# A change to a kernel

A Trainium2 kernel in raw Bass for eight cores. Each change is traced through the code before it is run; then its result is given, and at the end why.

## The inputs

From the reference program:

~~~python
D_MODEL = 2048
BATCH = 8
SEQ = 4096
DEPTH = 2
DEC_BATCH = 16
DEC_SEQ = 64
PAST_LEN = 2048
CHUNK = 64
C_CONV = D_MODEL // 2
C_RET = D_MODEL // 2
D_MIX = C_CONV + C_RET
N_RET_HEADS = 8
RET_HEAD_DIM = C_RET // N_RET_HEADS
CONV_WIDTH = 31
CONV_STATE = CONV_WIDTH - 1
D_IN = 3 * C_CONV + 4 * C_RET
ROPE_BASE = 10000.0
EPS = 1e-6
kernel_name = "hybrid_conformer_conv_retention_stream_step"
def setup_inputs(seed: int = 0) -> dict:
    key = jax.random.key(seed)
    ks = jax.random.split(key, 14)
    f32 = jnp.float32
    nrm = lambda k, s: jax.random.normal(k, s, dtype=f32)
    return {
        "x_prompt": nrm(ks[0], (BATCH, SEQ, D_MODEL)),
        "x_sample": nrm(ks[1], (DEC_BATCH, DEC_SEQ, D_MODEL)),
        "cache_conv": nrm(ks[2], (DEPTH, DEC_BATCH, CONV_STATE, C_CONV)) * 0.5,
        "state_ret": nrm(ks[3], (DEPTH, DEC_BATCH, N_RET_HEADS, RET_HEAD_DIM, RET_HEAD_DIM)),
        "norm_pre": 1.0 + 0.01 * nrm(ks[4], (DEPTH, D_MODEL)),
        "w_in": nrm(ks[5], (DEPTH, D_MODEL, D_IN)) * D_MODEL ** -0.5,
        "conv_w": nrm(ks[6], (DEPTH, CONV_WIDTH, C_CONV)) * CONV_WIDTH ** -0.5,
        "conv_b": 0.01 * nrm(ks[7], (DEPTH, C_CONV)),
        "conv_ln_w": 1.0 + 0.01 * nrm(ks[8], (DEPTH, C_CONV)),
        "conv_ln_b": 0.01 * nrm(ks[9], (DEPTH, C_CONV)),
        "w_pw": nrm(ks[10], (DEPTH, C_CONV, C_CONV)) * C_CONV ** -0.5,
        "ret_gn_w": 1.0 + 0.01 * nrm(ks[11], (DEPTH, C_RET)),
        "w_out": nrm(ks[12], (DEPTH, D_MIX, D_MODEL)) * D_MIX ** -0.5,
        "norm_post": 1.0 + 0.01 * nrm(ks[13], (DEPTH, D_MODEL)),
    }
~~~

## The kernel

This version passes the check below. Parts that the changes do not touch are left out, as marked.

~~~python
import numpy as np
from contextlib import ExitStack
import concourse.bass as bass
import concourse.mybir as mybir
from concourse.bass_utils import run_bass_kernel_spmd
F32 = mybir.dt.float32
BF16 = mybir.dt.bfloat16
I32 = mybir.dt.int32
AF = mybir.ActivationFunctionType
ALU = mybir.AluOpType
AX = mybir.AxisListType
D = 2048
C = 1024
H = 8
HD = 128
CW = 31
CS = 30
SEQ = 4096
DS = 64
PAST = 2048
EPS = 1e-6
NSMP = 2 * DS
NTOK = SEQ + NSMP
NT = 384
NSUB = NT // 128
NTILE = NTOK // NT
NSLAB = 38
SLABW = 4096
NSLOT = 12
HS = 31
NA = 8
NJ = 4
SEG = HS + DS
UD = 4352
U4S = 7424
U4W = 2 * SEG + HS + NT - NSMP - 24
P_NPRE = 0
P_CB = 16
P_LNW = 24
P_LNB = 32
P_GNW = 40
NPV = 48
K_OD1 = 0
K_OD2 = 8
K_ODEC = 16
K_KD128 = 24
K_KD64 = 32
K_NH = 40
K_IDF = 48
K_ONES = 176
NK = 304
GAM = [1.0 - 2.0 ** (-5.0 - h) for h in range(H)]
GRAN = 256
HT0 = NSLOT * 8192
X0 = HT0 + 2 * 12288
X_TH = X0
X_UB = X0 + 3072
X_U4 = X0 + 6144
X_WC = X_U4 + 4 * U4S
X_CF = X_WC + 16384
X_SQ = X_CF + 12288
X_ACC = X_SQ + 3072
X_LN = X_ACC + 3072
X_AC = X_LN + 4 * 1536
X_U32 = X_AC + 6144
ARB = X_U32 + 2048
R_VT = X0
R_RS = X0 + 16384
R_COS = X0 + 24576
R_ROT = X0 + 30720
R_KQ = X0 + 36864
R_MASK = X0 + 46080
R_RP = X0 + 50176
R_SM = X0 + 54272
R_KD = X0 + 57344
R_ON = X0 + 61440
R_RBF = X0 + 65536
R_RV = X0 + 69632
R_OT = X0 + 73728
R_JK = X0 + 76800
G_Y = X0 + 24576
G_Y1 = X0 + 39936
G_SGR = X0 + 36864
G_SGC = X0 + 17408
G_AC = X0 + 58368
G_ON1 = X0 + 70656
G_ON0 = X0 + 77824
O_Y = X0
O_TB = X0 + 24576
O_HTM = X0 + 65536
O_JK = X0 + 77824
WSEQ = []
# ... lines 93 to 99 left out
class Sched:
    def __init__(self):
        self.ops = []
        self.lastw = {}
        self.readers = {}
    def add(self, eng, fn, reads=(), writes=(), dma_sem=None, ndma=0, after=()):
        idx = len(self.ops)
        deps = {}
        for k in reads:
            w = self.lastw.get(k)
            if w is not None:
                deps[w] = True
            if k[0] == "P":
                for r in self.readers.get(k, ()):
                    if self.ops[r]["eng"] != eng:
                        deps.setdefault(r, False)
        for k in writes:
            w = self.lastw.get(k)
            if w is not None:
                deps.setdefault(w, False)
            for r in self.readers.get(k, ()):
                deps.setdefault(r, False)
        for d in after:
            deps.setdefault(d, False)
        for k in writes:
            self.lastw[k] = idx
            self.readers[k] = []
        ws = set(writes)
        for k in reads:
            if k not in ws:
                self.readers.setdefault(k, []).append(idx)
        self.ops.append(dict(eng=eng, fn=fn, deps=deps, dma_sem=dma_sem, ndma=ndma, signal=False))
        return idx
    def emit(self, nc, block, es):
# ... lines 134 to 156 left out
        semh = {s: es.enter_context(nc.semaphore(s)) for s in sorted(semnames)}
# ... lines 158 to 183 left out
        def _(e):
            run("pe", e)
        @block.vector
        def _(e):
            run("dve", e)
        @block.scalar
        def _(e):
            run("act", e)
        @block.gpsimd
        def _(e):
            run("pool", e)
        @block.sync
        def _(e):
            run("sp", e)
class Tile:
    def __init__(self, n):
        self.n = n
        self.first = n == 0
        self.last = n == NTILE - 1
        if n == 0:
            self.chunks = [(0, DS, "s0"), (DS, DS, "s1"), (128, 128, "p"), (256, 128, "p")]
            self.tails = [DS, 2 * DS]
        else:
            self.chunks = [(128 * s, 128, "p") for s in range(NSUB)]
            self.tails = [NT] if self.last else []
def gran(lo, n):
    return [("S", i) for i in range(lo // GRAN, (lo + n - 1) // GRAN + 1)]
def build_program():
    nc = bass.Bass("TRN2", target_bir_lowering=False)
    def din(name, shape, dt=F32):
        return nc.dram_tensor(name, list(shape), dt, kind="ExternalInput").ap()
    def dout(name, shape):
        return nc.dram_tensor(name, list(shape), F32, kind="ExternalOutput").ap()
    def dint(name, shape, dt):
        return nc.dram_tensor(name, list(shape), dt, kind="Internal").ap()
# ... lines 219 to 232 left out
    hT0d = dint("hT0d", [2, 128, 16 * NT], BF16)
# ... lines 234 to 243 left out
    S = Sched()
    with ExitStack() as es:
        def sb(name, shape, dt):
            return es.enter_context(nc.sbuf_tensor(name, list(shape), dt))
# ... lines 248 to 253 left out
        bank = [es.enter_context(nc.psum_tensor(f"bk{i}", [128, 512], F32)) for i in range(8)]
        def v32(off, n):
            return arena[:, off // 4:off // 4 + n]
        def v16(off, n):
            return arena[:, off // 4:off // 4 + n // 2].bitcast(BF16)
# ... lines 259 to 263 left out
        def kws(i):
            return gran(8192 * i, 8192)
        HTO = [HT0, HT0 + 12288]
        hTb = [v16(o, 16 * NT).rearrange("p (k t) -> p k t", k=16) for o in HTO]
        def khT(i):
            return gran(HTO[i], 12288)
        def khTs(i, s, half=None):
            rng = range(16) if half is None else range(8 * half, 8 * half + 8)
            return [k for kc in rng for k in gran(HTO[i] + kc * 768 + s * 256, 256)]
        free = list(range(8))
        def take():
            return free.pop(0)
        def give(b):
            free.append(b)
        def bk(b):
            return ("P", b)
# ... lines 280 to 293 left out
        def stcol(n):
            o = stc[0]
            stc[0] += n
            assert stc[0] <= 192
            return o
        A_SS, A_V, A_R, A_T = [stcol(4) for _ in range(4)]
        G_ = [[stcol(8) for _ in range(8)] for _ in range(2)]
        E_SSQ = stcol(16)
        E_SS, E_V, E_R, E_T = [stcol(4) for _ in range(4)]
        chains = []
        def tick():
            for c in list(chains):
                try:
                    next(c)
                except StopIteration:
                    chains.remove(c)
        def drain(c):
            if c in chains:
                for _ in c:
                    pass
                chains.remove(c)
# ... lines 315 to 319 left out
        def pump():
            while wp[0] < len(WSEQ) and released.get(WSEQ[wp[0]][2], False):
# ... lines 322 to 328 left out
                if len(wops) == 1:
                    after = after + xops
                wops.append(S.add("pool", lambda e, l=l, i=i, s=s, src=(wall if direct else wb): [
                    e.dma_start(out=wslot[s], in_=src[l, i])], reads=[] if direct else [("wb", l, i)],
                    writes=kws(s), dma_sem=f"ws{s}", ndma=1, after=after))
# ... lines 334 to 336 left out
        def convert(k=1):
            for _ in range(k):
                if cvn[0] >= len(WSEQ):
                    return
                l, i, _s = WSEQ[cvn[0]]
                cvn[0] += 1
                pes = [j for j in range(len(S.ops) - 1, -1, -1) if S.ops[j]["eng"] == "pe"][:1]
                z = len(cvops) % 2
                cvops.append(S.add("pool", lambda e, l=l, i=i: [e.dma_start(out=wb[l, i], in_=wall[l, i])],
                                   writes=[("wb", l, i)], dma_sem=f"cv{z}", ndma=1, after=pes + cvops[-2:-1] + lasttr[-1:]))
        def rel(*slots):
            for s in slots:
                released[s] = True
            pump()
        def slab(l, i):
            s = cur[(l, i)]
            return wslot[s], kws(s)
        hc = [0]
        def hnext():
            hc[0] += 1
            return (hc[0] - 1) % 2
        def store_h0(l, hb):
            S.add("act", lambda e: [e.dma_start(out=hT0d[l], in_=v16(HTO[hb], 16 * NT))],
                  reads=khT(hb), writes=[("hT0d", l)], dma_sem="hs0", ndma=1)
        def load_h(l, n, hb, plain=True):
            if n == 0 and plain:
                S.add("sp", lambda e: [e.dma_start(out=v16(HTO[hb], 16 * NT), in_=hT0d[l])],
                      reads=[("hT0d", l)], writes=khT(hb), dma_sem=f"hl{hb}", ndma=1)
                return
            lasttr.append(S.add("sp", lambda e: [e.dma_start_transpose(out=hTb[hb], in_=hrow[l, n * NT:(n + 1) * NT, :])],
                  reads=[("hr", l, n, s) for s in range(NSUB)], writes=khT(hb), dma_sem=f"hl{hb}", ndma=1))
        def store_row(l, n, s, src, ks, sem):
            r0 = n * NT + s * 128
            S.add("act", lambda e: [e.dma_start(out=hrow[l, r0:r0 + 128, :], in_=src)], reads=ks,
                  writes=[("hr", l, n, s)], dma_sem=sem, ndma=1)
        def fm_group(l, i, cc, hb):
            w, kw = slab(l, i)
            wv = w.rearrange("p (kc c) -> p kc c", kc=16)
            b = take()
            def f(e):
                r = None
                for kc in range(16):
                    r = e.matmul(bank[b][:, :NT], lhsT=wv[:, kc, cc * 128:(cc + 1) * 128], rhs=hTb[hb][:, kc, :],
                                 start=(kc == 0), stop=(kc == 15))
                return r
            S.add("pe", f, reads=kw + khT(hb), writes=[bk(b)])
            return b
        def rms_small(ss, kss, z):
            va, ra, ta = [st[:, o + z:o + z + 1] for o in (A_V, A_R, A_T)]
            kva, kra, kta = [[("stA", z, q)] for q in range(3)]
            S.add("dve", lambda e: e.tensor_scalar(out=va, in0=ss, scalar1=1.0 / D, scalar2=EPS, op0=ALU.mult,
                                                   op1=ALU.add), reads=kss, writes=kva)
            rsqrt(va, ra, ta, kva, kra, kta)
            return ra, kra
        def a_scale(x, kx, hm, khm, r, kr):
            S.add("dve", lambda e: e.tensor_scalar(out=hm, in0=x, scalar1=r, scalar2=None, op0=ALU.mult),
                  reads=kx + kr, writes=khm)
        def a_tr(l, s, hm, khm, half, hb):
            b = take()
            tv = bank[b][:].bitcast(BF16)
            def tr(e):
                r = None
                for j in range(8):
                    kc = 8 * half + j
                    r = e.transpose(tv[:, j * 128:(j + 1) * 128], hm[:, kc * 128:(kc + 1) * 128], ident)
                return r
# ... lines 403 to 408 left out
            give(b)
        tiles = [Tile(n) for n in range(NTILE)]
        hm0 = [v16(8192 * 3 + 4096 * i, D) for i in range(2)]
        nprb = v32(8192 * 2, D)
        kNPR = gran(8192 * 2, 8192)
        def xo(g):
            return X_CF + 4096 if g == 2 else 8192 * (g if g < 2 else (g - 3) % 2)
        def kxb0(g):
            return gran(xo(g), 8192)
        def khm0(i):
            return gran(8192 * 3 + 4096 * i, 4096)
        def load_x0(g):
            return S.add("act", lambda e: [e.dma_start(out=v32(xo(g), D), in_=xin[128 * g:128 * g + 128, :])],
                         writes=kxb0(g), dma_sem=f"x{g % 4}", ndma=1)
        def stage_a0(n, hb):
            rr = [None] * NSUB
            def sq(k):
                g = 3 * n + k
                ss = st[:, A_SS + k:A_SS + k + 1]
                S.add("act", lambda e: e.activation(out=hm0[g % 2], in_=v32(xo(g), D), func=AF.Square, accum_out=ss),
                      reads=kxb0(g), writes=khm0(g % 2) + [("stS", k)])
                rr[k] = rms_small(ss, [("stS", k)], k)
            def norm(k):
                g = 3 * n + k
                r, kr = rr[k]
                S.add("dve", lambda e: e.scalar_tensor_tensor(
                    out=hm0[g % 2], in0=v32(xo(g), D), scalar=r, in1=nprb, op0=ALU.mult, op1=ALU.mult),
                    reads=kxb0(g) + kr + kNPR, writes=khm0(g % 2))
            def row(k):
                g = 3 * n + k
                if g + 2 < 3 * NTILE:
                    load_x0(g + 2)
                store_row(0, n, k, hm0[g % 2], khm0(g % 2), f"hs{g % 2}")
            sq(0)
            yield
            norm(0)
            sq(1)
            yield
            row(0)
            norm(1)
            yield
            row(1)
            yield
            yield
            sq(2)
            yield
            norm(2)
            yield
            row(2)
            yield
            yield
            yield
            load_h(0, n, hb)
            if n + 1 == NTILE:
                rel(0, 1, 2, 3)
        def stage_a_first(hb):
            hm = [hm0[0], hm0[1], v16(X_U4, D)]
            kh = [khm0(0), khm0(1), gran(X_U4, 4096)]
            for s in range(NSUB):
                S.add("act", lambda e, s=s: e.activation(out=hm[s], in_=v32(xo(s), D), func=AF.Square,
                                                         accum_out=st[:, A_SS + s:A_SS + s + 1]),
# ... lines 470 to 495 left out
        def kTH(i):
            return gran(X_TH + 1536 * i, 1536)
        def kUB(i, k=None):
            return gran(X_UB + 1536 * i, 1536) if k is None else gran(X_UB + 1536 * i + 768 * k, 768)
        def kU4(i):
            return gran(X_U4 + U4S * i, U4S)
        def kWC(c):
            return gran(X_WC + 2048 * c, 2048)
        def kCF(c):
            return gran(X_CF + 1536 * c, 1536)
        def kSQ(i):
            return gran(X_SQ + 1536 * i, 1536)
        def kAC(i):
            return gran(X_ACC + 1536 * i, 1536)
        def kLN(i):
            return gran(X_LN + 1536 * i, 1536)
        def kACT(c):
            return gran(X_AC + 768 * c, 768)
        def kUCT(pc):
            return gran(X_AC + 1024 * pc, 1024)
        def kU32(g):
            return gran(X_U32 + 1024 * g, 1024)
        def u4v(i, w):
            return v16(X_U4 + U4S * i, NJ * 2 * w).rearrange("p (c g w) -> p c g w", c=2, g=NJ)
        cc = [v32(X_CF + 2048 * i, 2 * 8 * HS).rearrange("p (b c w) -> p b c w", b=2, c=8) for i in range(2)]
        def load_cc(l):
            S.add("sp", lambda e: [e.dma_start(out=cc[l], in_=ccT[l])], writes=gran(X_CF + 2048 * l, 2048), dma_sem=f"cc{l}", ndma=1)
        def conv_hist(l):
            W = 2 * SEG + HS
            hh = v16(X_AC, 8 * W).rearrange("p (c w) -> p c w", c=8)
            kk = [k for c in range(8) for k in kACT(c)]
            S.add("dve", lambda e: e.memset(v16(X_AC, 8 * W), 0.0), writes=kk)
            for b in range(2):
                S.add("dve", lambda e, b=b: e.tensor_scalar(
                    out=hh[:, :, SEG * b:SEG * b + HS], in0=cc[l][:, b], scalar1=2.0, scalar2=None, op0=ALU.mult),
                    reads=gran(X_CF + 2048 * l, 2048), writes=kk)
            S.add("sp", lambda e: [e.dma_start(out=ud[l][:, :, 0:W].rearrange("c p w -> p c w"), in_=hh)],
                  reads=kk, writes=[("udh", l)], dma_sem="uh", ndma=1)
        def build_wc(l, cbs):
            for c in cbs:
                S.add("dve", lambda e, c=c: e.tensor_tensor(
                    out=Wc[:, c].rearrange("p g a w -> p (g a) w"),
                    in0=id4.unsqueeze(1).to_broadcast([128, NJ * NA, 32]),
                    in1=cwt[l][:, c * NJ * NA:(c + 1) * NJ * NA].unsqueeze(2).to_broadcast([128, NJ * NA, 32]),
                    op=ALU.mult), reads=[("cb16",), ("cw", l)], writes=kWC(c))
                yield
        def u_out(l, T, p, z):
            n = T.n
            udp = ud[l][2 * p:2 * p + 2].rearrange("k c w -> c k w")
            if T.first:
                S.add("sp", lambda e: [
                    e.dma_start(out=udp[:, :, HS:HS + DS], in_=ub[z][:, :, 0:DS]),
                    e.dma_start(out=udp[:, :, SEG + HS:SEG + HS + DS], in_=ub[z][:, :, DS:2 * DS]),
                    e.dma_start(out=udp[:, :, 2 * SEG + HS:2 * SEG + HS + NT - NSMP],
                                in_=ub[z][:, :, NSMP:NT])],
                    reads=kUB(z) + [("udh", l)], writes=[("ud", l, n, p)], dma_sem=f"uo{z}", ndma=3)
                c0, W = 0, U4W
            else:
                c0, W = 2 * SEG + n * NT - NSMP, NT + NA - 1
                S.add("sp", lambda e: [e.dma_start(out=udp[:, :, c0 + HS:c0 + HS + NT], in_=ub[z])],
                      reads=kUB(z), writes=[("ud", l, n, p)], dma_sem=f"uo{z}", ndma=1)
            for _ in range(1 if T.last else 2):
                yield
            rd = [("ud", l, n, p), ("udh", l)] + ([] if T.first else [("ud", l, n - 1, p)])
            S.add("sp", lambda e: [
                e.dma_start(out=v16(X_U4 + U4S * p, 8 * W)[32 * j:32 * j + 32].rearrange("c (k w) -> c k w", k=8),
                            in_=ud[l][2 * p:2 * p + 2, :, c0 + 8 * j:c0 + 8 * j + W].rearrange(
                                "k (g c) w -> c (k g) w", g=NJ))
                for j in range(NJ)], reads=rd, writes=kU4(p), dma_sem=f"u4{p}", ndma=NJ)
        def conv(l, T, cb):
            P = pv[l]
            p = cb // 2
            W = U4W if T.first else NT + NA - 1
            u4 = u4v(p, W)[:, cb % 2]
            b = take()
            def f(e):
                r = None
                for kind in ((0, 1) if T.first else (2,)):
                    for a in range(NA):
                        for g in range(NJ):
# ... lines 576 to 605 left out
        def ln_chain(l, T):
            P = pv[l]
# ... lines 608 to 633 left out
                                                            op=ALU.add), reads=kCF(c) + kLN(1), writes=kCF(c))
                S.add("act", lambda e, c=c: e.activation(
                    out=actc[:, c, :], in_=cf32[:, c, :], func=AF.Silu, bias=P[:, P_LNB + c:P_LNB + c + 1],
                    scale=P[:, P_LNW + c:P_LNW + c + 1]), reads=kCF(c) + [("pv",)], writes=kACT(c))
                if c % 2:
                    yield
            S.add("sp", lambda e: [e.dma_start(out=acd[l, T.n], in_=v16(X_AC, 8 * NT))],
                  reads=[k for c in range(8) for k in kACT(c)], writes=[("acd", l, T.n)], dma_sem="acs", ndma=1)
        def tails(l, T):
            for g in range(len(T.tails)):
                for pc in range(4):
                    b = take()
                    def f(e, g=g, pc=pc, b=b):
                        e.matmul(bank[b][:32, 0:128], lhsT=u32[g][:, 2 * pc, :], rhs=identf, start=True, stop=True)
                        return e.matmul(bank[b][:32, 128:256], lhsT=u32[g][:, 2 * pc + 1, :], rhs=identf,
                                        start=True, stop=True)
                    S.add("pe", f, reads=kU32(g) + [("kt",)], writes=[bk(b)])
                    S.add("act", lambda e, b=b, pc=pc: e.activation(out=ucT[:, pc * 256:(pc + 1) * 256],
                                                                    in_=bank[b][:32, 0:256], func=AF.Copy, scale=0.5),
                          reads=[bk(b)], writes=kUCT(pc))
                    give(b)
                dst = ncs[l, g] if T.first else ncp[l]
                S.add("sp", lambda e, dst=dst: [e.dma_start(out=dst, in_=ucT[2:32, :])],
                      reads=[k for pc in range(4) for k in kUCT(pc)], writes=[("o_nc", l, T.n, g)],
                      dma_sem="onc", ndma=1)
                for _ in range(4):
                    yield
        def phase1(l, hb):
            for n, T in enumerate(tiles):
                hn = hnext()
                sa = None
                if l == 0 and not T.last:
                    sa = stage_a0(n + 1, hn)
                    if n > 0:
                        chains.append(sa)
                for p in range(4):
                    z = p % 2
                    for q in range(4):
                        gi = 4 * p + q
                        i, cc = 2 * p + q // 2, q % 2
                        cb = 2 * p + cc
                        b = fm_group(l, i, cc, hb)
                        if q < 2:
                            S.add("act", lambda e, b=b, cc=cc: e.activation(out=th[cc], in_=bank[b][:, :NT],
# ... lines 678 to 689 left out
                        if q == 3:
                            uo = u_out(l, T, p, z)
                            next(uo)
                            chains.append(uo)
                        if n > 0 and gi in (2, 4, 6, 8):
                            conv(l, tiles[n - 1], gi - 2)
                            conv(l, tiles[n - 1], gi - 1)
                            if gi == 8:
                                chains.append(ln_chain(l, tiles[n - 1]))
                        if T.last and q % 2:
                            rel(cur[(l, i)])
                        if gi == (4 if n == 0 else 2) and (l == 1 or T.last):
                            if T.last:
                                load_h(l, 0, hn)
                            else:
                                load_h(l, n + 1, hn)
                        if n == 0 and gi == (12 if l else 4):
                            chains.append(build_wc(l, range(0 if l else 6, 8)))
                        if l == 0 and n == 0 and gi == 8:
                            conv_hist(1)
                        if l == 0 and n == 0 and gi == 0:
                            chains.append(sa)
                        if n == 0 and gi == (2 if l else 12):
                            store_h0(l, hb)
                        if 0 < n < NTILE - 1 and (gi == (9 if l else 13) or (l == 1 and gi == 14)):
                            convert()
                        tick()
                if sa is not None:
                    drain(sa)
                if T.first:
                    chains.append(tails(l, T))
                hb = hn
            T = tiles[-1]
            def end():
                for j in range(4):
                    conv(l, T, 2 * j)
                    conv(l, T, 2 * j + 1)
                    yield
                yield from ln_chain(l, T)
                yield from tails(l, T)
            chains.append(end())
            return hb
        vtm = [v16(R_VT + 8192 * i, 4 * C).rearrange("p (c v) -> p c v", c=4) for i in range(2)]
# ... lines 733 to 741 left out
        on = [v16(R_ON + 2048 * i, 1024).rearrange("p (c h d) -> p c h d", c=4, h=2) for i in range(2)]
# ... lines 743 to 747 left out
        def kVT(z, ci, j=None):
            o = R_VT + 8192 * z + 2048 * ci
            return gran(o, 2048) if j is None else gran(o + 1024 * j, 1024)
        def kKQ(i, w, h=None):
            o = R_KQ + 3072 * i + 1536 * w
            return gran(o, 1536) if h is None else gran(o + 768 * h, 768)
        def kRP(h):
            return gran(R_RP + 512 * h, 512)
        def kRS(b, h=None):
            return gran(R_RS + 4096 * b, 4096) if h is None else gran(R_RS + 4096 * b + 512 * h, 512)
        kMASK = gran(R_MASK, 4096)
        def load_cos(n):
            z = n % 2
            S.add("sp", lambda e: [e.dma_start(out=cs[z], in_=cstab[n])], writes=gran(R_COS + 3072 * z, 3072),
                  dma_sem=f"cos{z}", ndma=1)
        def rotary(dst, ki, w, bA, bB, r, n):
            t = rot[r]
            z = n % 2
            kcs = gran(R_COS + 3072 * z, 3072)
            def kr(q):
                return gran(R_ROT + 3072 * r + 768 * q, 768)
            for q, (b, o) in enumerate(((bA, 0), (bA, NT), (bB, NT), (bB, 0))):
                S.add("dve", lambda e, q=q, b=b, o=o: e.tensor_tensor(
                    out=t[q], in0=bank[b][:, :NT], in1=cs[z][:, o:o + NT], op=ALU.mult),
                    reads=[bk(b)] + kcs, writes=kr(q))
            for hh in range(2):
                S.add("dve", lambda e, hh=hh: e.tensor_tensor(
                    out=dst[0:64, hh, :], in0=t[0][64 * hh:64 * hh + 64], in1=t[2][64 * hh:64 * hh + 64],
                    op=ALU.subtract), reads=kr(0) + kr(2), writes=kKQ(ki, w, hh))
                S.add("dve", lambda e, hh=hh: e.tensor_tensor(
                    out=dst[64:128, hh, :], in0=t[1][64 * hh:64 * hh + 64], in1=t[3][64 * hh:64 * hh + 64],
                    op=ALU.add), reads=kr(1) + kr(3), writes=kKQ(ki, w, hh))
        def ret_pair(l, T, p):
# ... lines 781 to 801 left out
            else:
                b = take()
                tv = bank[b][:].bitcast(BF16).rearrange("p (h c d) -> p h c d", h=2, c=4)
                def tr(e):
                    r = None
                    for hh in range(2):
                        for ci, (c0, L, slot) in enumerate(T.chunks):
                            r = e.transpose(tv[:L, hh, ci, :], kTt[:, hh, c0:c0 + L], ident)
                    return r
                S.add("pe", tr, reads=kKQ(ki, 0) + [("cb16",)], writes=[bk(b)])
                for hh in range(2):
                    for lo, hi, L, kc in ((0, 2, 64, K_KD64), (2, 4, 128, K_KD128)):
                        S.add("act", lambda e, hh=hh, lo=lo, hi=hi, L=L, kc=kc: e.activation(
                            out=kd[ix[hh]][:L, lo:hi, :], in_=tv[:L, hh, lo:hi, :], func=AF.Copy,
                            scale=kt[:L, kc + hs[hh]:kc + hs[hh] + 1]), reads=[bk(b), ("kt",)], writes=kKD[hh])
                give(b)
                yield
                yield
            for hh in range(2):
                h = hs[hh]
                b = take()
                def f(e, hh=hh, b=b):
                    r = None
                    for ci, (c0, L, slot) in enumerate(T.chunks):
                        r = e.matmul(bank[b][:L, c0:c0 + L], lhsT=kTt[:, hh, c0:c0 + L], rhs=qTt[:, hh, c0:c0 + L],
                                     start=True, stop=True)
                    return r
                S.add("pe", f, reads=kKQ(ki, 0, hh) + kKQ(ki, 1, hh), writes=[bk(b)])
                for lo, hi, L in (((0, 128, 64), (128, 384, 128)) if T.first else ((0, 384, 128),)):
                    c = (hi - lo) // L
                    S.add("dve", lambda e, hh=hh, h=h, b=b, lo=lo, hi=hi, L=L, c=c: e.tensor_tensor(
                        out=Sm[ix[hh]][:L, lo:hi].rearrange("p (c i) -> p c i", c=c),
                        in0=bank[b][:L, lo:hi].rearrange("p (c i) -> p c i", c=c),
                        in1=mask[:L, h, :L].unsqueeze(1).to_broadcast([L, c, L]), op=ALU.mult),
                        reads=[bk(b)] + kMASK, writes=kSM[hh])
                give(b)
            yield
            if not T.first:
                if not T.last:
                    yield
                for hh in range(2):
                    S.add("act", lambda e, hh=hh: e.activation(
                        out=kd[ix[hh]][:, 0:3, :], in_=ktx[z][:, hh], func=AF.Copy,
                        scale=kt[:, K_KD128 + hs[hh]:K_KD128 + hs[hh] + 1]), reads=kKX + [("kt",)], writes=kKD[hh])
                yield
            for hh in range(2):
                h = hs[hh]
                b = take()
                def f(e, hh=hh, h=h, b=b):
                    r = None
                    for ci, (c0, L, slot) in enumerate(T.chunks):
                        r = e.matmul(bank[b][:, ci * 128:(ci + 1) * 128], lhsT=kd[ix[hh]][:L, ci, :],
                                     rhs=vtm[vz][:L, ci, h * 128:(h + 1) * 128], start=True, stop=True)
                    return r
                S.add("pe", f, reads=kKD[hh] + [k for ci in range(nch) for k in kVT(vz, ci, p // 2)], writes=[bk(b)])
                o = 2 if T.first else 0
                if T.first:
                    for q in range(2):
                        S.add("act", lambda e, hh=hh, h=h, q=q: e.activation(
                            out=Rbf[ix[hh]][:, q, :], in_=Rs[q][:, h, :], func=AF.Copy),
                            reads=kRS(q, h), writes=kRB[hh])
                S.add("act", lambda e, hh=hh, h=h, o=o: e.activation(
                    out=Rbf[ix[hh]][:, o, :], in_=Rp[:, h, :], func=AF.Copy), reads=kRP(h), writes=kRB[hh])
                if T.first:
                    for q in range(2):
                        S.add("dve", lambda e, h=h, q=q, b=b: e.scalar_tensor_tensor(
# ... lines 868 to 871 left out
                for ci in range(o, nch):
                    first, last = ci == o, ci == nch - 1
                    src, ks = (Rp[:, h, :], kRP(h)) if first else (Rv[ix[hh]][:, ci - 1 - o, :], kRV[hh])
                    dst, kd_ = (Rp[:, h, :], kRP(h)) if last else (Rv[ix[hh]][:, ci - o, :], kRV[hh])
                    S.add("dve", lambda e, src=src, dst=dst, b=b, ci=ci, g=g: e.scalar_tensor_tensor(
                        out=dst, in0=src, scalar=g, in1=bank[b][:, ci * 128:(ci + 1) * 128], op0=ALU.mult,
# ... lines 878 to 889 left out
            NB = Q
# ... lines 891 to 895 left out
                def f(e, hh=hh, h=h, b=b):
                    r = None
                    for ci, (c0, L, slot) in enumerate(T.chunks):
                        o = bank[b][:L, ci * 128:(ci + 1) * 128]
                        e.matmul(o, lhsT=Sm[ix[hh]][:L, c0:c0 + L], rhs=vtm[vz][:L, ci, h * 128:(h + 1) * 128],
                                 start=True, stop=False)
                        r = e.matmul(o, lhsT=qTt[:, hh, c0:c0 + L], rhs=Rbf[ix[hh]][:, ci, :], start=False,
                                     stop=True)
                    return r
# ... lines 905 to 919 left out
            def c8(o):
                return st[:, o:o + 8].rearrange("p (h c) -> p h c", h=2)
            def od(o):
                return kt[:, o + hs[0]:o + hs[0] + 2].unsqueeze(2).to_broadcast([128, 2, 4])
            def kg(x):
                return [("g", z, x)]
# ... lines 926 to 942 left out
            yield
            for hh in range(2):
                for ci, (c0, L, slot) in enumerate(T.chunks):
                    x = 4 * hh + ci
                    S.add("act", lambda e, hh=hh, ci=ci, L=L, x=x: e.activation(
                        out=on[z][:L, ci, hh, :], in_=bank[ob[hh]][:L, ci * 128:(ci + 1) * 128], func=AF.Identity,
                        bias=st[:L, NB + x:NB + x + 1], scale=st[:L, A + x:A + x + 1]),
                        reads=[bk(ob[hh])] + kg("a") + kg("q"), writes=kON)
                give(ob[hh])
            yield
            r0 = n * NT
            cols = slice(256 * p, 256 * p + 256)
            segs = (((0, 1, 64, 0), (1, 2, 64, 64), (2, 4, 128, 128)) if T.first else ((0, 3, 128, 0),))
            S.add("sp", lambda e: [e.dma_start(
                out=ond[l, r0 + t0:r0 + t0 + (hi - lo) * L, cols].rearrange("(c t) e -> t c e", c=hi - lo),
                in_=on[z][:L, lo:hi].rearrange("p c h d -> p c (h d)")) for lo, hi, L, t0 in segs],
                reads=kON, writes=[("ond", l, n, p)], dma_sem=f"ot{z}", ndma=len(segs))
            if T.first and p == 3:
                for q in range(2):
                    S.add("sp", lambda e, q=q: [e.dma_start(out=nrs[l, q].rearrange("h d e -> d h e"), in_=Rs[q])],
                          reads=kRS(q), writes=[("o_rs", l, q)], dma_sem=f"ors{q}", ndma=1)
        def phase2(l, hb):
            def vgroup(T, hx, vi):
                nch = len(T.chunks)
                vh, ci = divmod(vi, nch)
                c0, L, slot = T.chunks[ci]
                vz = T.n % 2
                sl = [slab(l, 16 + 2 * vh + k) for k in range(2)]
                wv = [q[0].rearrange("p (kc c) -> p kc c", kc=8) for q in sl]
                b = take()
                def f(e):
                    r = None
                    for kc in range(16):
                        r = e.matmul(bank[b][:L, :], lhsT=hTb[hx][:, kc, c0:c0 + L], rhs=wv[kc // 8][:, kc % 8, :],
                                     start=(kc == 0), stop=(kc == 15))
                    return r
                S.add("pe", f, reads=sl[0][1] + sl[1][1] + khTs(hx, c0 // 128), writes=[bk(b)])
                S.add("act", lambda e: e.activation(
                    out=vtm[vz][:L, ci, vh * 512:(vh + 1) * 512], in_=bank[b][:L, :], func=AF.Copy),
                    reads=[bk(b)], writes=kVT(vz, ci, vh))
                give(b)
                if T.last and ci == nch - 1:
                    rel(cur[(l, 16 + 2 * vh)], cur[(l, 17 + 2 * vh)])
                tick()
            for vi in range(8):
                vgroup(tiles[0], hb, vi)
                if vi == 4:
                    S.add("sp", lambda e: [e.dma_start(out=v32(R_MASK, 1024), in_=masks)], writes=kMASK,
                          dma_sem="mask", ndma=1)
                if vi == 5:
                    load_cos(0)
                if vi == 6:
                    for q in range(2):
                        S.add("sp", lambda e, q=q: [e.dma_start(out=Rs[q], in_=sret[l, q].rearrange("h d e -> d h e"))],
                              writes=kRS(q), dma_sem=f"rs{q}", ndma=1)
            for n, T in enumerate(tiles):
                hn = hnext() if not T.last else hlast
                vi = 0
                for p in range(4):
                    ki = (4 * n + p) % 3
                    for w in range(2):
                        i = 8 + 2 * p + w
                        bA = fm_group(l, i, 0, hb)
                        tick()
                        if p == 0 and w == 0 and not T.last:
                            load_h(l, n + 1, hn)
                        if p == 3 and w == 0 and not T.last:
                            load_cos(n + 1)
                        if not T.last and n > 0 and w == 0 and p in (1, 3):
                            convert()
                        bB = fm_group(l, i, 1, hb)
                        rotary(kq[ki][w], ki, w, bA, bB, w, n)
                        give(bA)
                        give(bB)
                        if n == NTILE - 2 and p == 3 and w == 1:
                            hlast = hnext()
                            load_h(l, 0, hlast)
                        if n == 2 and p == 2 and w == 0:
                            load_on(l, 0)
                        if T.last:
                            rel(cur[(l, i)])
                        if w == 1:
                            if n == 0 and p == 0:
                                S.add("dve", lambda e: e.memset(v32(R_RP, 1024), 0.0), writes=gran(R_RP, 4096))
                            chains.append(ret_pair(l, T, p))
                        tick()
                        if not T.last and (w == 1 or p >= 2):
                            vgroup(tiles[n + 1], hn, vi)
                            vi += 1
                        if T.last:
                            if w == 1 or p >= 1:
                                gr_group(l, 0, vi, hn)
                                vi += 1
                                tick()
                hb = hn
            return hb
        sgc = v16(G_SGC, 8 * NT).rearrange("p (m t) -> p m t", m=8)
        def acoff(n):
            return X0 + 30720 if n == 0 else G_AC + 6144 * (n % 2)
        def acv(n):
            return v16(acoff(n), 8 * NT).rearrange("p (m t) -> p m t", m=8)
        onO = [G_ON0, G_ON1]
        onv = [v16(o, 8 * NT).rearrange("p (m t) -> p m t", m=8) for o in onO]
        def load_on(l, n):
            z = n % 2
            lasttr.append(S.add("sp", lambda e: [e.dma_start_transpose(out=onv[z], in_=ond[l, n * NT:(n + 1) * NT, :])],
                  reads=[("ond", l, n, p) for p in range(4)],
                  writes=gran(onO[z], 6144), dma_sem=f"onl{z}", ndma=1))
        def load_ac(l, n):
            z = n % 2
            S.add("sp", lambda e: [e.dma_start(out=v16(acoff(n), 8 * NT), in_=acd[l, n])],
                  reads=[("acd", l, n)], writes=gran(acoff(n), 6144), dma_sem=f"acl{z}", ndma=1)
        def store_y(l, n, hf):
            z = n % 2
            o = yoff(n, hf)
            S.add("sp", lambda e: [e.dma_start(out=ymd[l, n][:, hf * 8 * NT:(hf + 1) * 8 * NT], in_=v16(o, 8 * NT))],
                  reads=gran(o, 6144), writes=[("ymd", l, n, hf)], dma_sem=f"ys{z}{hf}", ndma=1)
        def yoff(n, hf):
            if n == 0 and hf == 1:
                return X0 + 8192
            return G_Y + 15360 * (n % 2) + 6144 * hf
        def yv(n, hf):
            return v16(yoff(n, hf), 8 * NT).rearrange("p (m t) -> p m t", m=8)
        def gr_group(l, n, c, hb):
            P = pv[l]
            z = n % 2
            b = fm_group(l, 20 + c // 2, c % 2, hb)
            j = (X0 + 14336 if n == 0 else G_SGR) + 768 * (c % 4)
            kj = gran(j, 768)
            S.add("act", lambda e: e.activation(out=v16(j, NT), in_=bank[b][:, :NT], func=AF.Silu), reads=[bk(b)],
                  writes=kj)
            S.add("dve", lambda e: e.scalar_tensor_tensor(
                out=yv(n, 1)[:, c, :], in0=onv[z][:, c, :], scalar=P[:, P_GNW + c:P_GNW + c + 1],
                in1=v16(j, NT), op0=ALU.mult, op1=ALU.mult),
                reads=kj + [("pv",)] + gran(onO[z] + 768 * c, 768), writes=gran(yoff(n, 1) + 768 * c, 768))
            give(b)
# ... lines 1079 to 1120 left out
                        def f(e, wv=wv, mm=mm, b=b, n=n):
                            r = None
                            for kc in range(8):
                                r = e.matmul(bank[b][:, :NT], lhsT=wv[:, kc, mm * 128:(mm + 1) * 128],
                                             rhs=acv(n)[:, kc, :], start=(kc == 0), stop=(kc == 7))
                            return r
# ... lines 1127 to 1144 left out
        def load_ym(l, n):
            z = n % 2
            S.add("sp", lambda e: [e.dma_start(out=v16(O_Y + 12288 * z, 16 * NT), in_=ymd[l, n])],
                  reads=[("ymd", l, n, 0), ("ymd", l, n, 1)], writes=gran(O_Y + 12288 * z, 12288),
                  dma_sem=f"yl{z}", ndma=1)
        def load_wp(l):
            S.add("sp", lambda e: [e.dma_start(out=wpb, in_=wpost[l])], writes=kWP, dma_sem="wpb", ndma=1)
        def load_x4(l, n, s):
            r0 = n * NT + s * 128
            src = xin if l == 0 else x1
            S.add("act", lambda e: [e.dma_start(out=v32(8192 * xs4l[l][s], D), in_=src[r0:r0 + 128, :])],
                  reads=([("x1", n, s)] if l == 1 else []), writes=gran(8192 * xs4l[l][s], 8192), dma_sem=f"xr{s}",
                  ndma=1)
# ... lines 1158 to 1207 left out
        def phase4(l):
# ... lines 1209 to 1213 left out
            if l == 0:
                hcur = hnext()
                npo = HTO[1 - hcur]
                S.add("sp", lambda e: [e.dma_start(out=v32(npo, D), in_=npreb[1])], writes=gran(npo, 8192),
                      dma_sem="npr", ndma=1)
            for n, T in enumerate(tiles):
                z = n % 2
                order = [(s, cg) for s in range(NSUB) for cg in range(4)]
                for gi, (s, cg) in enumerate(order):
# ... lines 1223 to 1226 left out
                    def f(e, wv=wv, s=s, b=b, z=z):
                        r = None
                        for kc in range(16):
                            r = e.matmul(bank[b][:], lhsT=ymv[z][:, kc, s * 128:(s + 1) * 128],
                                         rhs=wv[kc // 8][:, kc % 8, :], start=(kc == 0), stop=(kc == 15))
                        return r
# ... lines 1233 to 1237 left out
                        in1=wpb[:, cg * 512:(cg + 1) * 512], op=ALU.mult), reads=[bk(b)] + kWP,
                        writes=gran(O_TB + 8192 * ti + 2048 * cg, 2048))
                    S.add("act", lambda e, s=s, cg=cg, b=b: e.activation(
                        out=jk4[cg % 2], in_=bank[b][:], func=AF.Square,
                        accum_out=st[:, E_SSQ + 4 * s + cg:E_SSQ + 4 * s + cg + 1]),
                        reads=[bk(b)], writes=[("ssq", s, cg)] + gran(O_JK + 1024 * (cg % 2), 1024))
                    give(b)
                    if gi == 1 and not T.last:
                        load_ym(l, n + 1)
                    if gi == 3 and T.last and l == 0:
                        load_h(1, 0, hcur, False)
                    last_s = all(o[0] != s for o in order[gi + 1:])
                    if last_s:
                        chains.append(resid(l, n, s, ti, npo))
                    if T.last and l == 0 and s == NSUB - 1:
                        rel(cur[(l, 30 + 2 * cg)], cur[(l, 31 + 2 * cg)])
                        if cg == 3:
                            released[11] = True
                    tick()
# ... lines 1257 to 1259 left out
        for s in range(NSUB):
            xops.append(load_x0(s))
        S.add("pool", lambda e: [e.dma_start(out=cb16[:], in_=cbf)], writes=[("cb16",)], dma_sem="c0", ndma=1)
        S.add("sp", lambda e: [e.dma_start(out=cwt[0][:], in_=cwv[0])], writes=[("cw", 0)], dma_sem="cw0", ndma=1)
# ... lines 1264 to 1269 left out
        pump()
        hb = hnext()
        for _ in build_wc(0, range(6)):
            pass
# ... lines 1274 to 1276 left out
        for l in range(2):
# ... lines 1278 to 1280 left out
            hb = phase4(l)
        while chains:
            tick()
        S.add("sp", None)
# ... lines 1285 to 1326 left out
def _columns():
    cols = []
    for i in range(4):
        cols.append(C + 256 * i + np.arange(256))
        cols.append(256 * i + np.arange(256))
    for p in range(4):
        for base in (3 * C + C, 3 * C):
            half = np.concatenate([base + 256 * p + np.arange(64), base + 256 * p + 128 + np.arange(64)])
            cols.append(np.concatenate([half, half + 64]))
    return np.concatenate(cols), np.concatenate([6 * C + np.arange(C), 2 * C + np.arange(C)])
_CACHE = {}
# ... lines 1338 to 1350 left out
    def cols256(w, n):
        return w.reshape(16, 128, n, 256).transpose(2, 1, 0, 3).reshape(n, 128, SLABW)
    def half512(w, n):
        return w.reshape(2, 8, 128, n, 512).transpose(3, 0, 2, 1, 4).reshape(2 * n, 128, SLABW)
# ... lines 1355 to 1398 left out
~~~

## The check

Each version is built for the chip and then run in the instruction-level simulator with its race detector on. The run must end, and the outputs must be finite and agree with the reference within bounds. A version can fail by a data race, a semaphore race, a deadlock, NaN or inf, wrong values, a read of memory that it has not written, or a refusal by the build. The simulator fills memory that was never written with NaN and refuses most reads of bytes that still belong to an earlier tile.

## Change 1, to the kernel above

~~~diff
--- before.py
+++ after.py
@@ -457,7 +457,6 @@
             row(2)
             yield
             yield
-            yield
             load_h(0, n, hb)
             if n + 1 == NTILE:
                 rel(0, 1, 2, 3)
@@ -554,7 +553,7 @@
                 c0, W = 2 * SEG + n * NT - NSMP, NT + NA - 1
                 S.add("sp", lambda e: [e.dma_start(out=udp[:, :, c0 + HS:c0 + HS + NT], in_=ub[z])],
                       reads=kUB(z), writes=[("ud", l, n, p)], dma_sem=f"uo{z}", ndma=1)
-            for _ in range(1 if T.last else 2):
+            for _ in range(1 if T.last else (8, 5, 3, 2)[p] if T.first else 2):
                 yield
             rd = [("ud", l, n, p), ("udh", l)] + ([] if T.first else [("ud", l, n - 1, p)])
             S.add("sp", lambda e: [
@@ -640,6 +639,8 @@
             S.add("sp", lambda e: [e.dma_start(out=acd[l, T.n], in_=v16(X_AC, 8 * NT))],
                   reads=[k for c in range(8) for k in kACT(c)], writes=[("acd", l, T.n)], dma_sem="acs", ndma=1)
         def tails(l, T):
+            for _ in range(4 if T.first else 0):
+                yield
             for g in range(len(T.tails)):
                 for pc in range(4):
                     b = take()
@@ -661,11 +662,6 @@
         def phase1(l, hb):
             for n, T in enumerate(tiles):
                 hn = hnext()
-                sa = None
-                if l == 0 and not T.last:
-                    sa = stage_a0(n + 1, hn)
-                    if n > 0:
-                        chains.append(sa)
                 for p in range(4):
                     z = p % 2
                     for q in range(4):
@@ -708,14 +704,14 @@
                         if l == 0 and n == 0 and gi == 8:
                             conv_hist(1)
                         if l == 0 and n == 0 and gi == 0:
-                            chains.append(sa)
-                        if n == 0 and gi == (2 if l else 12):
+                            chains.append(stage_a0(1, hn))
+                        if l == 0 and gi == 11 and n + 2 < NTILE:
+                            chains.append(stage_a0(n + 2, hb))
+                        if n == 0 and gi == (2 if l else 15):
                             store_h0(l, hb)
                         if 0 < n < NTILE - 1 and (gi == (9 if l else 13) or (l == 1 and gi == 14)):
                             convert()
                         tick()
-                if sa is not None:
-                    drain(sa)
                 if T.first:
                     chains.append(tails(l, T))
                 hb = hn
@@ -837,8 +833,7 @@
                 give(b)
             yield
             if not T.first:
-                if not T.last:
-                    yield
+                yield
                 for hh in range(2):
                     S.add("act", lambda e, hh=hh: e.activation(
                         out=kd[ix[hh]][:, 0:3, :], in_=ktx[z][:, hh], func=AF.Copy,
@@ -949,7 +944,8 @@
                         bias=st[:L, NB + x:NB + x + 1], scale=st[:L, A + x:A + x + 1]),
                         reads=[bk(ob[hh])] + kg("a") + kg("q"), writes=kON)
                 give(ob[hh])
-            yield
+            if not T.last:
+                yield
             r0 = n * NT
             cols = slice(256 * p, 256 * p + 256)
             segs = (((0, 1, 64, 0), (1, 2, 64, 64), (2, 4, 128, 128)) if T.first else ((0, 3, 128, 0),))
@@ -995,8 +991,12 @@
                     for q in range(2):
                         S.add("sp", lambda e, q=q: [e.dma_start(out=Rs[q], in_=sret[l, q].rearrange("h d e -> d h e"))],
                               writes=kRS(q), dma_sem=f"rs{q}", ndma=1)
+            hbs = [hb, hnext()]
+            load_h(l, 1, hbs[1])
+            hc[0] += NTILE - 1
             for n, T in enumerate(tiles):
-                hn = hnext() if not T.last else hlast
+                hb, hn = hbs[n], hbs[n + 1]
+                hbs.append(hb)
                 vi = 0
                 for p in range(4):
                     ki = (4 * n + p) % 3
@@ -1004,8 +1004,6 @@
                         i = 8 + 2 * p + w
                         bA = fm_group(l, i, 0, hb)
                         tick()
-                        if p == 0 and w == 0 and not T.last:
-                            load_h(l, n + 1, hn)
                         if p == 3 and w == 0 and not T.last:
                             load_cos(n + 1)
                         if not T.last and n > 0 and w == 0 and p in (1, 3):
@@ -1014,9 +1012,6 @@
                         rotary(kq[ki][w], ki, w, bA, bB, w, n)
                         give(bA)
                         give(bB)
-                        if n == NTILE - 2 and p == 3 and w == 1:
-                            hlast = hnext()
-                            load_h(l, 0, hlast)
                         if n == 2 and p == 2 and w == 0:
                             load_on(l, 0)
                         if T.last:
@@ -1026,6 +1021,8 @@
                                 S.add("dve", lambda e: e.memset(v32(R_RP, 1024), 0.0), writes=gran(R_RP, 4096))
                             chains.append(ret_pair(l, T, p))
                         tick()
+                        if p == 3 and w == 1 and not T.last:
+                            load_h(l, (n + 2) % NTILE, hb)
                         if not T.last and (w == 1 or p >= 2):
                             vgroup(tiles[n + 1], hn, vi)
                             vi += 1
@@ -1034,8 +1031,7 @@
                                 gr_group(l, 0, vi, hn)
                                 vi += 1
                                 tick()
-                hb = hn
-            return hb
+            return hn
         sgc = v16(G_SGC, 8 * NT).rearrange("p (m t) -> p m t", m=8)
         def acoff(n):
             return X0 + 30720 if n == 0 else G_AC + 6144 * (n % 2)
@@ -1244,7 +1240,7 @@
                     give(b)
                     if gi == 1 and not T.last:
                         load_ym(l, n + 1)
-                    if gi == 3 and T.last and l == 0:
+                    if gi == 3 and n == 2 and l == 0:
                         load_h(1, 0, hcur, False)
                     last_s = all(o[0] != s for o in order[gi + 1:])
                     if last_s:
~~~

### Trace

1. The diff, hunk by hunk.
- H1, `stage_a0`: one `yield` fewer before `load_h(0, n, hb)`; touches `hTb[hb]`, `hl{hb}`.
- H2, `u_out`: for tile 0 the U4 load is delayed by 8, 5, 3, 2 yields; touches `kU4(p)`, `ud`, `u4{p}`.
- H3, `tails`: four leading yields for tile 0; touches `u32`, `ucT` (`X_AC`), `onc`.
- H4/H5, `phase1`: `stage_a0(n+2, hb)` starts at gi 11 of tile n; `drain(sa)` goes; `store_h0` for l=0 moves to gi 15; touches x buffers, `hm0`, `stS`/`stA`, `rel(0,1,2,3)`.
- H6/H7, `ret_pair`: the last tile gains a yield early and loses one before the `ond` store.
- H8 to H12, `phase2`: `hbs` list, `hc[0] += 10`, `load_h` moved to p=3, w=1, `return hn`.
- H13, `phase4`: `load_h(1, 0, hcur, False)` moves from tile 10 to tile 2.

2. Basis. `Sched.add` derives dependencies from the order of the `add` calls, so a fault needs a changed record order or an untracked key. NTILE = 4224/384 = 11. `phase1` ticks once per gi, T = 16n + gi, and a chain appended at gi runs its first segment in that same tick. `emit` and `run` are left out.

3. `stage_a0` after H1, offset from its start: +0 sq0; +1 norm0, sq1; +2 row0, norm1; +3 row1; +5 sq2; +6 norm2; +7 row2; +10 `load_h`. Chain 1 starts at T=0 and loads at T=10 into hn = 1. Chain n+2 starts at gi 11 of tile n and loads at tile n+1, gi 5. Chain 2 starts at T=11, one tick after chain 1 has ended, so `rr`, `stS`, `hm0` are never shared by two live chains.

4. Which buffer does that load overwrite? Tile n has hb = n%2 (first `hnext()` gives 0). Chain n+2 writes hb of tile n, which tile n+2 uses. The load is recorded during tile n+1, after every `fm_group` of tile n and after `store_h0` at T=15 (load at T=21). `writes=khT(hb)` takes those readers as dependencies. Tile n+2 begins 11 ticks later, so dropping `drain` loses nothing. Tile 1 reads buffer 1 from T=16, loaded at T=10.

5. Last trips. Chain 10 starts in tile 8 and loads buffer 0 at tile 9, gi 5, then calls `rel(0,1,2,3)`. Slots 0 to 3 hold x, `nprb`, `hm0`; the last norm and row (g=32) are recorded at +6, +7, and `load_x0` stops at g+2 < 33. The weight loads carry `writes=kws(s)` on the same granules, so they wait. Tile 10 loads tile 0 into hn = 1 at gi 2, after tile 9's reads.

6. x buffers. `xo(g)` alternates 0, 8192 for g ≥ 3; x(g+2) is loaded in `row(g%3)` after `norm` read x(g). Chain 1 loads x5, x6, x7 at T=2, 3, 7; chain 2 reads x6 at T=11 and x7 at T=12, both already recorded. The loads of x3, x4 lie in left-out lines and keep their place.

7. Transposing streams. `load_h` and `load_on` both issue from "sp", one stream; the Trainium skill, "DMA: Bandwidth & Descriptors", warns of corruption between different streams. The `ktx` load in `ret_pair` is left out. `convert` reads `lasttr[-1:]`, which only changes which earlier transpose it follows.

8. H2. `next(uo)` consumes the first yield at gi 4p+3; with k yields the load is recorded at tick 4p+3+k−1. p=0: 3+7 = 10; p=1: 7+4 = 11; p=2: 11+2 = 13; p=3: 15+1 = 16. The tile-0 convs are recorded in tile 1 at gi 2, 4, 6, 8, i.e. T=18, 20, 22, 24, all later. Does tile 1's load into `kU4(p)` overtake them? It comes at T=20, 24, 28, 32, after conv p at 18, 20, 22, 24. The `udh` and `ud` keys in `rd` are written before each.

9. H3. `tails` is appended after T=15. Yields fill T=16 to 19; g=0 is recorded at T=20; four yields fill T=20 to 23; g=1 is recorded at T=24. `ln_chain(tile 0)` is appended at tile 1, gi 8, also T=24, behind `tails` in `chains`. `ucT` aliases `actc` in `X_AC`: could the two interleave? A g body, its four copies and its store, is added with no yield in between, so the store's read of `kUCT` precedes any Silu write to `kACT`, and those writes depend on it through shared granules. Is `u32` rewritten in tile 1? Its writer is in left-out lines 678 to 689; `Tile.tails` is empty for n=1. PSUM: each `take()` in `tails` is given back in the same segment.

10. `phase2` buffers, l=0. `phase1` leaves hc = 12 and returns hb = 1. `hnext()` gives 12%2 = 0, so hbs = [1, 0], then 1, 0, …; hbs[n+2] = hbs[n]. hc becomes 13 + 10 = 23. The old code called `hnext` ten times plus once for `hlast`: 23 as well. The n=10 trip reads hbs[11], appended at n=9, equal to 0; old `hlast` was 22%2 = 0. `return hn` gives 0, as before.

11. The new `load_h(l, 1, hbs[1])`: buffer 0 last served `phase1` tile 10, whose reads are all recorded; `hrow` rows of tile 1 were stored earlier under `("hr", l, 1, s)`. Its first reader, `vgroup(tiles[1], hn)`, follows and reads `khTs` granules inside `khT`.

12. In-loop load at p=3, w=1 into hb: both `fm_group` calls of that trip are the last readers of tile n's data, and tile n's vgroups ran during n−1. The vgroup after the load reads hn, the other buffer. At n=9, (11)%11 = 0 reloads `hT0d` into hbs[9] = 0, which `gr_group(l, 0, vi, hn)` reads at n=10. At n=8 tile 10 goes into hbs[8] = 1 = hbs[10]. For l=1 the same arithmetic holds with either parity of hb provided `hnext()` differs from hb, which `phase1` ensures since hb is its last `hnext()`.

13. H6/H7. For tile 10 the `kd` copy and everything up to `give(ob[hh])` slips one tick and the `ond` store keeps its tick; total length is unchanged. Up to `give(ob[hh])` this is the spacing middle tiles already have, but tile 10 ticks differently: per p, four ticks plus `gr_group` ticks, none for p=0, w=0. Buffer indices `ix`, `z` and the `ob` takes are left out. An empty `free` list would stop the build; `gr_group` holds one bank only within its call, as `vgroup` does, and ticks after `give`. The delayed p=3 reads of `kd`, `vtm` fall one tick further into `phase3`, whose early writes are left out; its aliases `G_AC` (over `R_KD`, `R_ON`) and `G_SGC` cannot be checked.

14. H13. `load_h(1, 0, hcur, False)` reads `("hr", 1, 0, s)`, s = 0..2, stored by `resid` chains appended at tile 0, gi 3, 7, 11. Tile 2, gi 3 is 16 ticks after the last append. If `resid` stores later than that, the load gets no dependency and reads unwritten DRAM; `resid` is left out. In the printed lines `hcur` has no other user in `phase4`: `npo` is the other buffer.

15. Weighing. No printed line yields a certain fault. Possible ones, by order met: bank exhaustion at build from step 13, then step 13's slip into `phase3`, then step 14. The riskiest new access that can be closed is the load into the buffer just read, closed by `writes=khT(hb)` against the recorded `fm_group` readers. The forecast is a pass.

Verdict before the run: it passes the check (chance of passing: 72 in 100).

### Result

The version failed with a semaphore race.

~~~text
SemaphoreRace: Activation (I-50175) waits for semaphore $116 d_hs0 >= 32, which can be met by Activation (I-50165) (incremented it to 32) and also by Activation (I-50170) (incremented it to 48): on hardware the wait may pass after either.
~~~

## Trying a fix

The message names one wait, `d_hs0 >= 32`, that increments to 32 and 48 can meet. `store_row` signals hs0 for even g, and so does `store_h0`. Counting from g=4 (16), row 6 at T=13 makes 32 and `store_h0`, now at gi 15, makes 48. At T=16 `sq(2)` rewrites `hm0[0]` and waits for row 6 at 32. The 48 is ordered neither after that wait nor after row 6's completion. Likely I-50165, I-50170 and I-50175 are these three. Chain 2 starting at gi 11, with the move to gi 15, put the store between row 6 and the reuse. The store needs a count that no row store shares. Its own semaphore supplies that; returning it to gi 12 might also do, but would undo the move.

~~~diff
--- before.py
+++ after.py
@@ -358,5 +358,5 @@
         def store_h0(l, hb):
             S.add("act", lambda e: [e.dma_start(out=hT0d[l], in_=v16(HTO[hb], 16 * NT))],
-                  reads=khT(hb), writes=[("hT0d", l)], dma_sem="hs0", ndma=1)
+                  reads=khT(hb), writes=[("hT0d", l)], dma_sem="ht0", ndma=1)
         def load_h(l, n, hb, plain=True):
             if n == 0 and plain:
~~~

Row stores alone then raise hs0, and each later even row first waits for the previous one through `hm0[0]`. The new semaphore rises once per layer; the second store is ordered after the reads of `hT0d` in layer 0. It costs one semaphore, with names likely gathered from the operations. A second race, or the slip of tile 10 into `phase3`, could still show, as could the earlier `load_h(1, 0, hcur, False)`. A pass is more likely than not. Chance of passing: 77 in 100.

The patched version passed the check.

The run confirms that a separate name for `store_h0` ends the race; the patched version was not run on a chip. It cures the fault: no row store of `stage_a0` can now fill the count of `store_h0`, nor the reverse. It keeps gi 15 and the early chain, and gives up one semaphore. "Row stores alone then raise hs0" guessed at left-out lines: the names that `resid` passes to `store_row` are not printed. The counts 16, 32 and 48 likewise assume that the left-out lines of `stage_a_first` put no store on hs0; the message's 32 and 48 agree with that.

## Why change 1 failed

The Trainium skill, "DMA: Bandwidth & Descriptors", gives the rule: two DMAs in flight on one semaphore can fill each other's count. Here `store_h0` could fill part of the count that `sq(2)` awaits from row 6. A chip could then overwrite `hm0[0]` while row 6's store still reads it, corrupting `hrow` (not run). Before the change, `sq(0)` of g=6 came behind the bank read of T=16 (tile 1, gi 0), whose matmuls need the `load_h` that waited for g=4. What guarded that wait on "sp" is not printed.

The trace in hindsight. Step 2 set the basis: "a fault needs a changed record order or an untracked key". The fault did come with a changed record order, but the trace weighed such changes by keys alone. That assumes that a dependency on a DMA becomes a wait that only that DMA can meet. Step 4 then checked `store_h0` at T=15 only as a reader of `khT(hb)`, and step 1 listed no `hs` semaphore. The printed semaphore names, laid on step 3's own offsets for row0 and sq2, were enough to find the overlap.

Step 3 also miscounts "+10 `load_h`". Two yields remain after `row(2)`, so the load is at +9: T=9 for chain 1 and gi 4 for later chains. Chain 2 thus starts two ticks after chain 1 has ended, not one. Steps 4 and 5 should read T=20, 12 ticks, T=9 and gi 4; their conclusions stand.

The patched version leaves the lines suspected in steps 13 and 14 alone, and it passes the simulator check.

To carry over. When a change moves a DMA or a chain of DMAs in a hand-scheduled kernel, expand every semaphore name, formatted ones included, and list the increments and waits per name in record order. A later DMA on the same semaphore can meet the wait for an earlier one, unless it is ordered after that wait or after the earlier DMA's completion, or the waiting engine already comes behind that completion. Across engines, record order alone gives none of these.
